# Stick-breaking scores moved from fp32 matmuls to three-pass float32r matmuls, with the q/k staging, gate-row buffers and waits rearranged

A Trainium2 kernel in raw Bass, reviewed for correctness before it was run.

## The reference

~~~python
import math
import jax, jax.numpy as jnp
from jax import lax
import numpy as np
D_MODEL = 1024
BATCH = 1
SEQ = 1024
DEPTH = 1
N_MEM = 256
MLSTM_HEADS = 4
MLSTM_HEAD_DIM = D_MODEL // 8
SB_HEADS = 4
SB_HEAD_DIM = D_MODEL // 16
MEM_HEADS = 4
MEM_HEAD_DIM = D_MODEL // 16
D_MLSTM = MLSTM_HEADS * MLSTM_HEAD_DIM
D_SB = SB_HEADS * SB_HEAD_DIM
D_MEMX = MEM_HEADS * MEM_HEAD_DIM
D_MIX = D_MLSTM + D_SB + D_MEMX
CONV_WIDTH = 4
CHUNK = 128
Q_BLOCK = 128
EPS = 1e-6
SPLIT_SIZES = (D_MLSTM,) * 5 + (MLSTM_HEADS, MLSTM_HEADS) + (D_SB,) * 4 + (D_MEMX,) * 2
D_IN = sum(SPLIT_SIZES)
kernel_name = "hybrid_mlstm_stickbreak_memxattn_layer"
def rmsnorm(x, g):
    xf = x.astype(jnp.float32)
    y = xf * lax.rsqrt(jnp.mean(xf * xf, axis=-1, keepdims=True) + EPS)
    return (y * g.astype(jnp.float32)).astype(x.dtype)
def head_rmsnorm(h, g):
    y = h * lax.rsqrt(jnp.mean(h * h, axis=-1, keepdims=True) + EPS)
    return y * g.astype(jnp.float32).reshape(h.shape[-2:])
def split_heads(a, n):
    return a.reshape(a.shape[:-1] + (n, a.shape[-1] // n))
def causal_dwconv(x, w, b):
    c = x.shape[-1]
    y = lax.conv_general_dilated(x, w[:, None, :], window_strides=(1,),
                                 padding=[(w.shape[0] - 1, 0)],
                                 dimension_numbers=("NWC", "WIO", "NWC"),
                                 feature_group_count=c)
    return y + b
def mlstm_chunkwise(q, k, v, i_pre, f_pre):
    B, S, H, d = q.shape
    nc = S // CHUNK
    k = k * (d ** -0.5)
    logf = jax.nn.log_sigmoid(f_pre)
    def chunks4(a):
        return a.reshape(B, nc, CHUNK, H, a.shape[-1]).transpose(1, 0, 3, 2, 4)
    def chunks3(a):
        return a.reshape(B, nc, CHUNK, H).transpose(1, 0, 3, 2)
    mask = jnp.tril(jnp.ones((CHUNK, CHUNK), dtype=bool))
    def step(carry, inp):
        C, n, m = carry
        qb, kb, vb, ib, fb = inp
        b = jnp.cumsum(fb, axis=-1)
        dmat = b[..., :, None] - b[..., None, :] + ib[..., None, :]
        dmat = jnp.where(mask, dmat, -jnp.inf)
        inter = b + m[..., None]
        m_t = jnp.maximum(inter, jnp.max(dmat, axis=-1))
        dexp = jnp.exp(dmat - m_t[..., None])
        inter_w = jnp.exp(inter - m_t)
        s = jnp.einsum("bhtd,bhsd->bhts", qb, kb) * dexp
        num = (jnp.einsum("bhts,bhse->bhte", s, vb)
               + inter_w[..., None] * jnp.einsum("bhtd,bhde->bhte", qb, C))
        den = jnp.sum(s, axis=-1) + inter_w * jnp.einsum("bhtd,bhd->bht", qb, n)
        h = num / jnp.maximum(jnp.abs(den), jnp.exp(-m_t))[..., None]
        b_last = b[..., -1]
        a_end = b_last[..., None] - b + ib
        m_new = jnp.maximum(b_last + m, jnp.max(a_end, axis=-1))
        w_end = jnp.exp(a_end - m_new[..., None])
        decay = jnp.exp(b_last + m - m_new)
        C_new = decay[..., None, None] * C + jnp.einsum("bhs,bhsd,bhse->bhde", w_end, kb, vb)
        n_new = decay[..., None] * n + jnp.einsum("bhs,bhsd->bhd", w_end, kb)
        return (C_new, n_new, m_new), h
    init = (jnp.zeros((B, H, d, v.shape[-1]), jnp.float32),
            jnp.zeros((B, H, d), jnp.float32),
            jnp.zeros((B, H), jnp.float32))
    _, hs = lax.scan(step, init, (chunks4(q), chunks4(k), chunks4(v), chunks3(i_pre), chunks3(logf)))
    return hs.transpose(1, 0, 3, 2, 4).reshape(B, S, H, v.shape[-1])
def stick_breaking_attention(q, k, v):
    B, S, H, d = q.shape
    scale = d ** -0.5
    outs = []
    for blk in range(S // Q_BLOCK):
        t0 = blk * Q_BLOCK
        t1 = t0 + Q_BLOCK
        qb, kb, vb = q[:, t0:t1], k[:, :t1], v[:, :t1]
        z = jnp.einsum("bthd,bshd->bhts", qb, kb) * scale
        strict = jnp.arange(t1)[None, :] < (t0 + jnp.arange(Q_BLOCK))[:, None]
        sp = jax.nn.softplus(z)
        log_beta = z - sp
        log_1m = jnp.where(strict, -sp, 0.0)
        suffix = lax.cumsum(log_1m, axis=3, reverse=True) - log_1m
        a = jnp.where(strict, jnp.exp(log_beta + suffix), 0.0)
        outs.append(jnp.einsum("bhts,bshd->bthd", a, vb))
    return jnp.concatenate(outs, axis=1)
def memory_cross_attention(q, k, v):
    scores = jnp.einsum("bthd,bmhd->bhtm", q, k) * (q.shape[-1] ** -0.5)
    p = jax.nn.softmax(scores, axis=-1)
    return jnp.einsum("bhtm,bmhd->bthd", p, v)
def setup_inputs(seed: int = 0) -> dict:
    key = jax.random.key(seed)
    ks = jax.random.split(key, 16)
    f32 = jnp.float32
    nrm = lambda k, s: jax.random.normal(k, s, f32)
    return {
        "x": nrm(ks[0], (BATCH, SEQ, D_MODEL)),
        "mem": nrm(ks[1], (BATCH, N_MEM, D_MODEL)),
        "g_pre": 1.0 + 0.05 * nrm(ks[2], (D_MODEL,)),
        "w_in": nrm(ks[3], (D_MODEL, D_IN)) * D_MODEL ** -0.5,
        "conv_w": nrm(ks[4], (CONV_WIDTH, 2 * D_MLSTM)) * CONV_WIDTH ** -0.5,
        "conv_b": 0.01 * nrm(ks[5], (2 * D_MLSTM,)),
        "i_bias": 0.1 * nrm(ks[6], (MLSTM_HEADS,)),
        "f_bias": jnp.linspace(3.0, 6.0, MLSTM_HEADS, dtype=f32) + 0.1 * nrm(ks[7], (MLSTM_HEADS,)),
        "g_mlstm_head": 1.0 + 0.05 * nrm(ks[8], (D_MLSTM,)),
        "g_sb_head": 1.0 + 0.05 * nrm(ks[9], (D_SB,)),
        "g_mem_head": 1.0 + 0.05 * nrm(ks[10], (D_MEMX,)),
        "g_mem": 1.0 + 0.05 * nrm(ks[11], (D_MODEL,)),
        "w_mem_kv": nrm(ks[12], (D_MODEL, 2 * D_MEMX)) * D_MODEL ** -0.5,
        "w_out": nrm(ks[13], (D_MIX, D_MODEL)) * D_MIX ** -0.5,
        "g_post": 1.0 + 0.05 * nrm(ks[14], (D_MODEL,)),
    }
def reference(x, mem, g_pre, w_in, conv_w, conv_b, i_bias, f_bias, g_mlstm_head, g_sb_head,
              g_mem_head, g_mem, w_mem_kv, w_out, g_post):
    f32 = jnp.float32
    dt = x.dtype
    B, S, _ = x.shape
    split_idx = [int(i) for i in np.cumsum(SPLIT_SIZES)[:-1]]
    for _layer in range(DEPTH):
        h = rmsnorm(x, g_pre)
        u = h @ w_in
        (q_m, k_m, v_m, o_m, z_m, i_m, f_m,
         q_s, k_s, v_s, z_s, q_c, z_c) = jnp.split(u, split_idx, axis=-1)
        qk = causal_dwconv(jnp.concatenate([q_m, k_m], axis=-1).astype(f32),
                           conv_w.astype(f32), conv_b.astype(f32))
        q_m2, k_m2 = jnp.split(jax.nn.silu(qk), 2, axis=-1)
        h_m = mlstm_chunkwise(split_heads(q_m2, MLSTM_HEADS), split_heads(k_m2, MLSTM_HEADS),
                              split_heads(v_m.astype(f32), MLSTM_HEADS),
                              i_m.astype(f32) + i_bias.astype(f32),
                              f_m.astype(f32) + f_bias.astype(f32))
        h_m = jax.nn.sigmoid(o_m.astype(f32)) * head_rmsnorm(h_m, g_mlstm_head).reshape(B, S, D_MLSTM)
        y_m = h_m * jax.nn.silu(z_m.astype(f32))
        h_s = stick_breaking_attention(split_heads(q_s.astype(f32), SB_HEADS),
                                       split_heads(k_s.astype(f32), SB_HEADS),
                                       split_heads(v_s.astype(f32), SB_HEADS))
        y_s = head_rmsnorm(h_s, g_sb_head).reshape(B, S, D_SB) * jax.nn.silu(z_s.astype(f32))
        kv = rmsnorm(mem, g_mem) @ w_mem_kv
        k_c, v_c = jnp.split(kv.astype(f32), 2, axis=-1)
        h_c = memory_cross_attention(split_heads(q_c.astype(f32), MEM_HEADS),
                                     split_heads(k_c, MEM_HEADS), split_heads(v_c, MEM_HEADS))
        y_c = head_rmsnorm(h_c, g_mem_head).reshape(B, S, D_MEMX) * jax.nn.silu(z_c.astype(f32))
        y = jnp.concatenate([y_m, y_s, y_c], axis=-1).astype(dt) @ w_out
        x = x + rmsnorm(y, g_post)
    return x
_drawn_inputs = setup_inputs
def setup_inputs(seed=0):
    import zlib
    import numpy as np
    out = dict(_drawn_inputs(seed))
    spreads = {}
    factors = {'conv_b': 21.575,
     'i_bias': 200.0,
     'g_mlstm_head': 15.199,
     'g_sb_head': 4.649,
     'g_mem_head': 4.639,
     'g_mem': 3.259}
    for name, (base, spread) in spreads.items():
        noise = np.random.default_rng([zlib.crc32(name.encode()), seed]).standard_normal(out[name].shape)
        drawn = base * np.exp(spread * noise) if base else spread * noise
        out[name] = __import__('jax').numpy.asarray(drawn.astype(out[name].dtype))
    for name, factor in factors.items():
        out[name] = (out[name] * factor).astype(out[name].dtype)
    return out
~~~

## The kernel before

This version passed the check below.

Parts that the change does not touch are left out, as marked.

~~~python
from contextlib import ExitStack
import concourse.bass as bass
from concourse import mybir
ALU = mybir.AluOpType
ACT = mybir.ActivationFunctionType
AX_X = mybir.AxisListType.X
F32 = mybir.dt.float32
F32R = mybir.dt.float32r
BF16 = mybir.dt.bfloat16
P = 128
S = 1024
D = 1024
KT = D // P
NT = S // P
HALF = 512
NM = 256
H = 4
DH = 128
DA = 64
CW = 4
VW = DH + 1
EPS = 1e-6
NEG = -1e30
C_QM, C_KM, C_VM, C_OM, C_ZM, C_IF = 0, 512, 1024, 1536, 2048, 2560
C_QS, C_KS, C_VS, C_ZS, C_QC, C_ZC = 2568, 2824, 3080, 3336, 3592, 3848
PT_CW, PT_CB, PT_GPRE, PT_GMEM, PT_GM, PT_GS, PT_GC, N_PT = 0, 32, 40, 48, 56, 60, 62, 64
T_KS, T_VS, T_ZS, T_SB, T_CONV, T_VM, T_OUT, T_END = 4, 8, 10, 12, 24, 32, 36, 44
G_KS, G_VS, G_ZS, G_SB, G_CONV, G_VM, G_END = 4, 12, 20, 24, 48, 64, 80
CR = 4
PARTS = 4
ROUNDS = NT // 2
# ... lines 32 to 51 left out
def hybrid_layer(nc, x, mem, g_pre, w_in, conv_w, conv_b, i_bias, f_bias, g_mlstm_head, g_sb_head,
# ... lines 53 to 58 left out
    NSEG = len(seg_index)
    assert NSEG % 2 == 0
    with ExitStack() as ctx:
        def sem(name):
            return ctx.enter_context(nc.semaphore(name))
# ... lines 64 to 70 left out
        def place(reg, name, shape, dt=F32):
# ... lines 72 to 77 left out
            return t
        def again(reg, back):
            return {"at": back, "end": reg["end"]}
        r_ht = region(2 * KT * S * 4)
# ... lines 82 to 84 left out
        r_w = region(3 * KT * 264 * 4)
        r_qc = region((2 * S + 2 * NM + 2 * H * DA) * 4)
        r_os = region(NT * H * DA * 4)
        r_wk = region(14 * 1024)
        r_c = {"at": at["next"], "end": nc.sbuf_top}
        b_yg, b_qk, b_vm, b_w, b_qc, b_os, b_wk = (r["at"] for r in (r_yg, r_qk, r_vm, r_w, r_qc, r_os, r_wk))
        ht_hi = place(r_ht, "ht_hi", [P, KT, S], F32R)
        ht_lo = place(r_ht, "ht_lo", [P, KT, S], F32R)
        yg = place(r_yg, "yg", [P, KT, S])
        xr = place(again(r_yg, b_yg), "xr", [P, NT, D])
        qkm = place(r_qk, "qkm", [P, KT, S])
        q = again(r_qk, b_qk)
        mt_hi = place(q, "mt_hi", [P, KT, NM], F32R)
        mt_lo = place(q, "mt_lo", [P, KT, NM], F32R)
        q = again(r_qk, b_qk)
        qk_s = place(q, "qk_s", [P, 4 * S])
        v_s = place(q, "v_s", [P, NT, H * DA])
        row_iw = place(q, "row_iw", [H, NT, P])
        row_e = place(q, "row_e", [H, NT, P])
        q = again(r_qk, b_qk)
        xt = place(q, "xt", [P, 2, D])
        ot = place(q, "ot", [P, 2, D])
        gpost = place(q, "gpost", [P, D])
        sq_out = place(q, "sq_out", [P, D])
        vm = place(r_vm, "vm", [P, NT * H * VW])
        vm4 = vm[:, :].rearrange("p (c h e) -> p c h e", c=NT, h=H)
        q = again(r_vm, b_vm)
        mraw = place(q, "mraw", [P, 2, D])
        q = again(r_vm, b_vm)
        row_a = place(q, "row_a", [H, NT, P])
        row_m = place(q, "row_m", [H, NT, P])
        row_b = place(q, "row_b", [H, NT, P])
        row_d = place(q, "row_d", [H, NT, P])
        q = again(r_vm, b_vm)
        beta = place(q, "beta", [P, 2, S])
        keep = place(q, "keep", [P, 2, S])
        q = again(r_vm, b_vm)
        cb = place(q, "cb", [P, 2, S + 3])
        sg = place(q, "sg", [P, 2, S])
        wraw = place(r_w, "wraw", [P, KT, 264])
        whi = place(r_w, "whi", [P, KT, 264], F32R)
        wlo = place(r_w, "wlo", [P, KT, 264], F32R)
        q_c = place(r_qc, "q_c", [P, 2, S])
        k_c = place(r_qc, "k_c", [P, 2, NM])
        v_c = place(r_qc, "v_c", [P, 2, H * DA])
        os_ = place(r_os, "os", [P, NT, H, DA])
        q = again(r_wk, b_wk)
        at_ = place(q, "at", [P, 2, HALF])
        ts = place(q, "ts", [P, 2, HALF])
        sq_in = place(again(r_wk, b_wk + 4096), "sq_in", [P, D])
        sq_odd_out = place(again(r_wk, b_wk + 8192), "sq_odd_out", [P, D])
        qz = place(q, "qz", [P, 2, 2, P])
        q = again(r_wk, b_wk)
        pc = place(q, "pc", [P, H, NM])
        pct = place(q, "pct", [P, 2 * HALF])
        sqc = place(q, "sqc", [P, 2 * H, DA])
        hnc = place(q, "hnc", [P, 2 * H, DA])
        qcz = place(q, "qcz", [P, H, P])
        q = again(r_wk, b_wk)
        dm = place(q, "dm", [P, 2, H, P])
        iwb = place(q, "iwb", [P, 2, H, P])
        sqm = place(q, "sqm", [P, H, P])
        q = again(r_os, b_os)
        y_first = [place(q, name, [P, KT, P], F32R) for name in ("y_first_hi", "y_first_lo")]
        q = again(r_qc, b_qc)
        kst = place(q, "kst", [P, 2, H, P])
        qs2 = place(q, "qs2", [P, 2, H, P])
# ... lines 152 to 193 left out
        rso = place(r_c, "rso", [P, 2])
        ps = ctx.enter_context(nc.psum_tensor("ps", [P, 8 * HALF], F32))
        def bank(b, n=HALF, off=0, parts=P):
            return ps[0:parts, b * HALF + off:b * HALF + off + n]
        s_par = sem("s_par")
        s_mem = [sem("s_mem0"), sem("s_mem1")]
        s_x = [sem(f"s_x{i}") for i in range(4)]
        s_raw = [sem("s_raw0"), sem("s_raw1")]
        s_gw = sem("s_gw")
        w_hi, w_lo = sem("w_hi"), sem("w_lo")
        gw_hi, gw_lo = sem("gw_hi"), sem("gw_lo")
        c_ready = sem("c_ready")
        pt_done, pt_ready = sem("pt_done"), sem("pt_ready")
        rs_ready = sem("rs_ready")
        xn_ready = sem("xn_ready")
        sq_odd = sem("sq_odd")
        tr_done = sem("tr_done")
        hi_done, lo_done = sem("hi_done"), sem("lo_done")
        pj_done = sem("pj_done")
        pj_free = [sem("pj_free0"), sem("pj_free1")]
        gt_ready = sem("gt_ready")
        rt_done = sem("rt_done")
        row_act, row_dve = sem("row_act"), sem("row_dve")
        ct_done, ct_free = sem("ct_done"), sem("ct_free")
        s_rows = [sem("s_rows0"), sem("s_rows1")]
        s_dec = sem("s_dec")
        zs_sig, zs_gate = sem("zs_sig"), sem("zs_gate")
        q_staged, z_ready, sg_ready = sem("q_staged"), sem("z_ready"), sem("sg_ready")
        kp_ready = sem("kp_ready")
        a_ready, t_ready, t_ev = sem("a_ready"), sem("t_ready"), sem("t_ev")
        av_done, o_ready, o_ev = sem("av_done"), sem("o_ready"), sem("o_ev")
# ... lines 225 to 259 left out
        class Chain:
            def __init__(self, eng, s):
                self.eng, self.s, self.n, self.it, self.per, self.base = eng, s, 0, None, 0, 0
            def __call__(self, ins):
                ins.then_inc(self.s, 1)
                self.n += 1
                self.eng.wait_ge(self.s, self.n if self.it is None else self.it * self.per + self.n)
            def loop(self, it, per, first=0):
                self.n -= first * per
                self.it, self.per, self.base = it, per, self.n
            def end(self, end):
                assert self.n - self.base == self.per
                self.n, self.it = self.base + self.per * end, None
        block = ctx.enter_context(nc.Block())
        @block.sync
        def _(sp):
# ... lines 276 to 314 left out
            for row in range(2):
                sp.wait_ge(s_rows[row], 16)
            sp.dma_start(dec[:, :, :].rearrange("p h (c o) -> p (h c) o", o=1),
                         bass.AP(rows_dram.tensor, H * S + P - 1, [[0, P], [P, H * NT], [1, 1]]),
                         allow_slow_non_contiguous=True).then_inc(s_dec, 16)
            sp.wait_ge(w_lo, T_OUT)
            for a in range(2):
# ... lines 322 to 362 left out
            for half, added, count in ((1, ot_ready, after(0, NT - 1)), (0, ot_last, 1)):
                sp.wait_ge(added, count)
                cols_ = slice(HALF * half, HALF * half + HALF)
                sp.dma_start(out[0][S - P:S, cols_], ot[:, 1, cols_]).then_inc(s_out[1], 16)
            for a in range(2):
                sp.wait_ge(s_out[a], 16 * (ROUNDS + 1 + a))
        @block.gpsimd
        def _(pool):
# ... lines 371 to 389 left out
            pool.affine_select(out=maskd[:, :], in_=maskd[:, :], compare_op=ALU.is_ge, fill=NEG, base=0,
                               pattern=[[1, P]], channel_multiplier=-1).then_inc(c_ready, 1)
            def low(n, slot, dst=None, col=None):
                pool.wait_ge(w_hi, n + 1)
                raw = wraw[:, :, P * slot:P * slot + P]
                if dst is None:
                    hi, lo = whi[:, :, P * slot:P * slot + P], wlo[:, :, P * slot:P * slot + P]
                else:
                    hi, lo = ht_hi[:, :, col], ht_lo[:, :, col]
                pool.tensor_tensor(lo, raw, hi.bitcast(F32), ALU.subtract).then_inc(w_lo, 1)
            def low_by_dve(n, count):
                pool.wait_ge(w_lo, n)
                pool.wait_ge(dve_low, count)
                pool.sem_inc(w_lo, 1)
            for n in range(T_VS):
                low(n, n % 2)
            pool.wait_ge(gw_hi, 1)
            pool.tensor_tensor(wlo[:, :, 256:264], wraw[:, :, 256:264], whi[:, :, 256:264].bitcast(F32),
                               ALU.subtract).then_inc(gw_lo, 1)
            low(T_VS, 0)
            low_by_dve(T_VS + 1, 1)
            for n in range(T_ZS, T_SB):
                low(n, n % 2)
            pool.wait_ge(lo_done, 24)
            for half in range(2):
                pool.wait_ge(pj_free[half], G_VS // 2)
            with pool.Fori(0, 2) as hp:
                for what, j, part in order:
                    if what == "scores" and j % 2 == 0:
                        i = j // 2
                        pool.wait_ge(z_ready, after(hp * 16, 2 * i - 3))
                        pool.tensor_tensor(qz[:, i % 2, :, :],
                                           qk_s[:, bass.ds(hp * S + i * P, P)].unsqueeze(1).broadcast_to([P, 2, P]),
                                           own[:, :].unsqueeze(2).broadcast_to([P, 2, P]), ALU.mult).then_inc(q_staged, 1)
                    if what == "proj" and j % 2 == 1 and part == PARTS - 1:
                        low(T_SB + hp * 6 + j // 2, (j // 2) % 2)
            with pool.Fori(0, 4) as it:
                for a in range(2):
                    low(T_CONV + it * 2 + a, a)
            pool.wait_ge(pj_free[0], G_CONV // 2)
            pool.wait_ge(pj_free[1], G_CONV // 2)
            pool.wait_ge(av_done, after(0, 2 * NSEG - 1))
            pool.memset(r8[:, :], 1.0)
            for b in range(NT):
                pool.wait_ge(sc_done, after(0, b - 1))
                for m in range(2):
                    c = pool.tensor_tensor(qcz[:, 2 * m:2 * m + 2, :],
                                           q_c[:, m, P * b:P * b + P].unsqueeze(1).broadcast_to([P, 2, P]),
                                           own[:, :].unsqueeze(2).broadcast_to([P, 2, P]), ALU.mult)
                c.then_inc(qc_staged, 1)
                if b == 0:
                    for a in range(2):
# ... lines 442 to 447 left out
            def stage(c0, a):
# ... lines 449 to 451 left out
                pool.tensor_tensor(kst[:, b, :, :], qkm[:, H:2 * H, tok],
                                   ones[:, :, :].broadcast_to([P, H, P]), ALU.mult).then_inc(k_staged, 1)
                pool.wait_ge(s_nm[b], c0 * 8 + 16 * (a // 2 + 1))
                pool.tensor_tensor(dm[:, b, :, :], dm[:, b, :, :],
                                   maskd[:, :].unsqueeze(1).broadcast_to([P, H, P]), ALU.add).then_inc(nm_masked, 1)
                pool.wait_ge(s_iw[b], c0 * 8 + 16 * (a // 2 + 1))
                pool.wait_ge(n_done, after(c0, a - 2))
# ... lines 459 to 479 left out
        def _(pe):
            LOW = 2 * KT
            WEIGHTS_STAY = [(0, i, k) for k in range(KT) for i in range(2)] + [(1, 0, k) for k in range(KT)]
            WEIGHTS_MOVE = [(i, 0, k) for k in range(KT) for i in range(2)] + [(0, 1, k) for k in range(KT)]
            def product(dst, stat, move, passes, lo, first=0, end=3 * KT, before=None):
                for n in range(first, end):
                    i, j, k = passes[n]
                    if n == LOW and lo is not None:
                        pe.wait_ge(w_lo, lo)
                    if before is not None and n % 2 == 0 and n < LOW:
                        before(k)
# ... lines 491 to 493 left out
            htp, wp, mtp = (ht_hi, ht_lo), (whi, wlo), (mt_hi, mt_lo)
            def feature_group(slot, half, lo, part=None, b=None, before=None):
                size = 3 * KT // PARTS
                first, end = (0, 3 * KT) if part is None else (size * part, size * (part + 1))
                return product(bank(half if b is None else b), lambda i, k: wp[i][:, k, P * slot:P * slot + P],
                               lambda j, k: htp[j][:, k, half * HALF:half * HALF + HALF],
                               WEIGHTS_STAY, lo, first, end, before)
            def token_group(tt, b, n, lo, src=htp):
                return product(bank(b, n), lambda i, k: src[i][:, k, P * tt:P * tt + P],
                               lambda j, k: wp[j][:, k, 0:n], WEIGHTS_MOVE, lo)
# ... lines 504 to 518 left out
            for n in range(2):
                pe.wait_ge(w_hi, n + 1)
                product(bank(n, NM), lambda i, k: wp[i][:, k, P * n:P * n + P], lambda j, k: mtp[j][:, k, :],
                        WEIGHTS_STAY, n + 1, before=None if n else (lambda k: pe.wait_ge(lo_done, k + 1))
                        ).then_inc(pj_done, 1)
            def turn_half(h2, first=0, end=KT):
                for k in range(first, end):
                    turn_group(8 + 8 * h2 + k, range(4 * h2, 4 * h2 + 4), xr, k)
# ... lines 527 to 529 left out
            for n in range(2):
                pe.wait_ge(pj_free[n], 1)
                token_group(n, n, NM, 4, mtp).then_inc(pj_done, 1)
            pe.wait_ge(xn_ready, 10)
            turn_half(1, 0, 6)
            for g in range(4):
                half, a = g // 2, g % 2
                if half == 0:
                    pe.wait_ge(w_hi, T_KS + a + 1)
                pe.wait_ge(pj_free[a], G_KS // 2 + half)
                feature_group(a, half, T_KS + a + 1 if half == 0 else None, b=a,
                              before=(lambda k: pe.wait_ge(lo_done, 8 + 8 * half + k + 1)) if a == 0 else None
                              ).then_inc(pj_done, 1)
                if g == 0:
                    turn_half(1, 6, KT)
            for a in range(2):
                pe.wait_ge(w_hi, T_KS + 2 + a + 1)
                for half in range(2):
                    pe.wait_ge(pj_free[half], G_KS // 2 + 2 + a)
                    feature_group(a, half, T_KS + 2 + a + 1).then_inc(pj_done, 1)
            pe.wait_ge(w_hi, T_ZS)
            pe.wait_ge(gw_lo, 1)
            for tt in range(NT):
                pe.wait_ge(pj_free[tt % 2], G_VS // 2 + tt // 2)
                token_group(tt, tt % 2, 264, T_ZS).then_inc(pj_done, 1)
            pe.wait_ge(gt_ready, NT)
# ... lines 556 to 566 left out
            for a in range(2):
                pe.wait_ge(w_hi, T_ZS + a + 1)
                for half in range(2):
                    pe.wait_ge(pj_free[half], G_ZS // 2 + a)
                    for part in range(PARTS):
                        if a == half == 1 and part == PARTS - 1:
# ... lines 573 to 576 left out
            with pe.Fori(0, 2) as hp:
                for what, j, part in order:
                    if what == "proj":
                        tile, half = j // 2, j % 2
                        if part == 0:
                            if half == 0:
                                pe.wait_ge(w_hi, hp * 6 + (T_SB + tile + 1))
                            pe.wait_ge(pj_free[half], hp * 6 + (G_SB // 2 + tile))
                        last = feature_group(tile % 2, half, hp * 6 + (T_SB + tile + 1), part)
                        if part == PARTS - 1:
                            last.then_inc(pj_done, 1)
                        continue
                    i, hh = j // 2, j % 2
                    if what == "scores":
                        n = P * (i + 1)
                        pe.wait_ge(q_staged, after(hp * 8, i))
                        pe.wait_ge(sg_ready, after(hp * 16, j - 2))
                        for lo in range(0, n, HALF):
                            w = min(HALF, n - lo)
                            pe.matmul(bank(2 + 2 * hh + lo // HALF, w), qz[:, i % 2, hh, :],
                                      qk_s[:, bass.ds(hp * S + (2 * S + lo), w)], start=True, stop=(lo + w < n))
                        pe.matmul(bank(2 + 2 * hh + i // 4, P, P * (i % 4)), identb[:, :], maskb[:, :],
                                  start=False, stop=True).then_inc(z_ready, 1)
                    elif what == "turn":
                        g = seg_index[(j, part)]
                        pe.wait_ge(a_ready, after(hp * 16, j))
                        pe.wait_ge(t_ev, after(hp * NSEG, g - 1))
                        for s_ in range(4 * part, min(4 * part + 4, i + 1)):
                            last = pe.transpose(bank(6, P, P * (s_ % 4)), beta[:, hh, P * s_:P * s_ + P], ident[:, :])
                        last.then_inc(t_ready, 1)
                    else:
                        g = seg_index[(j, part)]
                        pe.wait_ge(t_ev, after(hp * NSEG, g))
                        if part == 0:
                            pe.wait_ge(o_ev, after(hp * 16, j - 1))
                        for s_ in range(4 * part, min(4 * part + 4, i + 1)):
# ... lines 613 to 616 left out
            with pe.Fori(0, 4) as it:
                for a in range(2):
                    pe.wait_ge(w_hi, it * 2 + (T_CONV + a + 1))
                    for half in range(2):
                        pe.wait_ge(pj_free[half], it * 2 + (G_CONV // 2 + a))
                        feature_group(a, half, it * 2 + (T_CONV + a + 1)).then_inc(pj_done, 1)
            def v_group(n):
                if n % NT == 0:
                    pe.wait_ge(w_hi, T_VM + 2 * (n // NT) + 2)
                pe.wait_ge(pj_free[n % 2], G_VM // 2 + n // 2)
                token_group(n % NT, n % 2, 256, T_VM + 2 * (n // NT) + 2).then_inc(pj_done, 1)
            def turn_out(b):
# ... lines 629 to 668 left out
            for half in range(2):
                pe.wait_ge(pj_free[half], G_END // 2)
            def m_scores(c0, a):
                pe.wait_ge(k_staged, after(c0, a))
# ... lines 673 to 744 left out
        def _(act):
            start(act, "act")
            chain = Chain(act, self_act)
            def func(dst, src, f, **kw):
                return act.activation(dst, src, f, **kw)
            act.preload_act_table_set("natural_log_exp_and_others")
            act.wait_ge(c_ready, 1)
            def high(n, slot, half_n, freed, col=None):
                act.wait_ge(s_raw[slot], half_n * 16 + 16)
                act.wait_ge(pj_done, freed)
                dst = whi[:, :, P * slot:P * slot + P] if col is None else ht_hi[:, :, col]
                func(dst, wraw[:, :, P * slot:P * slot + P], ACT.Copy).then_inc(w_hi, 1)
            def rms(tiles, src, at0, landed=None):
                for i, t in enumerate(tiles):
# ... lines 759 to 764 left out
            act.wait_ge(pt_done, 1)
            func(pt[:, :], bank(7, N_PT), ACT.Copy).then_inc(pt_ready, 1)
            def split_high(n, dst, width, g):
                act.wait_ge(tr_done, n + 1)
                func(dst, bank(2 + n % 6, width), ACT.Copy, scale=g).then_inc(hi_done, 1)
            act.wait_ge(pt_ready, 1)
            for k in range(KT):
                split_high(k, mt_hi[:, k, :], NM, pt[:, PT_GMEM + k:PT_GMEM + k + 1])
                if k % 4 == 3:
                    n = k // 4
                    act.wait_ge(s_raw[n], 16)
                    func(whi[:, :, P * n:P * n + P], wraw[:, :, P * n:P * n + P], ACT.Copy).then_inc(w_hi, 1)
            def x_rms(i):
                act.wait_ge(s_x[i], 16)
# ... lines 779 to 785 left out
                               pt[:, PT_GPRE + k:PT_GPRE + k + 1])
            x_rms(0)
            x_rms(1)
            x_high(0, range(0, 4))
            high(2, 0, 1, 1)
            high(3, 1, 1, 2)
            x_high(0, range(4, KT))
            x_rms(2)
            x_rms(3)
            high(4, 0, 2, 4)
            high(5, 1, 2, 4)
            act.wait_ge(s_gw, 16)
            func(whi[:, :, 256:264], wraw[:, :, 256:264], ACT.Copy).then_inc(gw_hi, 1)
            def sb_copy(g, tile, half, b):
                act.wait_ge(pj_done, g + 1)
                func(qk_s[:, tile * S + half * HALF:tile * S + half * HALF + HALF], bank(b), ACT.Copy
                     ).then_inc(pj_free[b], 1)
            x_high(1, range(0, 6))
            sb_copy(G_KS, 0, 0, 0)
            x_high(1, range(6, KT))
            sb_copy(G_KS + 1, 1, 0, 1)
            sb_copy(G_KS + 2, 0, 1, 0)
            high(T_KS + 2, 0, T_KS // 2 + 1, G_KS + 3)
            high(T_KS + 3, 1, T_KS // 2 + 1, G_KS + 4)
            sb_copy(G_KS + 3, 1, 1, 1)
            for a in range(2):
                sb_copy(G_KS + 4 + 2 * a, 2 + a, 0, 0)
                high(T_VS + a, a, T_VS // 2, G_KS + 4 + 2 * a + 2)
                sb_copy(G_KS + 5 + 2 * a, 2 + a, 1, 1)
            for a in range(2):
                high(T_ZS + a, a, T_ZS // 2, G_ZS)
            act.wait_ge(rt_done, 1)
# ... lines 818 to 820 left out
            def raw_gate(n):
                a, half = n // 2, n % 2
                act.wait_ge(pj_done, G_ZS + n + 1)
                func(yg[:, 4 + a, HALF * half:HALF * half + HALF], bank(half), ACT.Copy).then_inc(pj_free[half], 1)
            raw_gate(0)
            act.wait_ge(row_dve, 1)
# ... lines 827 to 832 left out
            act.wait_ge(row_dve, 16)
            func(flat(row_iw), flat(row_iw), ACT.Exp).then_inc(row_act, 1)
            act.wait_ge(row_dve, 17)
            act.dma_start(rows_dram[0].rearrange("h (c t) -> h c t", c=NT), row_m[:, :, :]).then_inc(s_rows[0], 16)
            act.wait_ge(row_act, 5)
            act.dma_start(rows_dram[1].rearrange("h (c t) -> h c t", c=NT), row_iw[:, :, :]).then_inc(s_rows[1], 16)
            act.wait_ge(ct_done, 1)
            func(cols[:, 0, :], bank(6, NT * H), ACT.Copy)
# ... lines 841 to 843 left out
            act.preload_act_table_set("sigmoid_and_others")
            act.wait_ge(s_rows[0], 16)
            with act.Fori(0, 2) as hp:
                for what, j, part in order:
                    if what == "scores":
# ... lines 849 to 854 left out
                        z = ps[:, (2 + 2 * hh) * HALF:(2 + 2 * hh) * HALF + n]
                        func(keep[:, hh, 0:n], z, ACT.Sigmoid, scale=-(DA ** -0.5)).then_inc(kp_ready, 1)
                        func(beta[:, hh, 0:n], z, ACT.Sigmoid, scale=DA ** -0.5).then_inc(sg_ready, 1)
                    if what == "proj" and part == PARTS - 1:
                        tile, half = j // 2, j % 2
# ... lines 860 to 862 left out
                        if tile < 2:
                            func(ygf[:, bass.ds(hp * (2 * S) + (tile * S + half * HALF), HALF)], bank(half), ACT.Sigmoid
                                 ).then_inc(pj_free[half], 1)
                        elif tile < 4:
                            act.wait_ge(ts_free, after(hp * 4, j - 4 - 2))
                            func(ts[:, half, :], bank(half), ACT.Sigmoid).then_inc(gs_ready, 1)
                        elif tile == 4:
                            func(ygf[:, bass.ds(hp * S + (6 * S + half * HALF), HALF)], bank(half), ACT.Sigmoid
                                 ).then_inc(gs_ready, 1)
                        if half == 1:
                            high(None, tile % 2, hp * 3 + (T_SB + tile + 2) // 2, hp * 12 + (G_SB + j + 1))
            for n in range(4):
                a, half = n // 2, n % 2
                act.wait_ge(pj_free[half], G_ZS // 2 + a + 1)
                if n < 2:
                    act.wait_ge(ts_free, after(0, 2 * 4 - 1))
                else:
                    act.wait_ge(zs_gate, n - 1)
                func(ts[:, n % 2, :], yg[:, 4 + a, HALF * half:HALF * half + HALF], ACT.Sigmoid).then_inc(zs_sig, 1)
            act.wait_ge(s_rows[1], 16)
            act.wait_ge(cb_zero, 1)
            with act.Fori(0, 4) as it:
                for a in range(2):
                    m = it * 2 + a
                    for half in range(2):
                        act.wait_ge(pj_done, it * 4 + (G_CONV + 2 * a + half + 1))
                        act.wait_ge(cv_sum, after(it * 2, a - 2))
                        func(cb[:, a, 3 + HALF * half:3 + HALF * half + HALF], bank(half), ACT.Copy
                             ).then_inc(pj_free[half], 1)
                    high(None, a, it + (T_CONV // 2 + 1), it * 4 + (G_CONV + 2 * a + 2))
                    for half in range(2):
                        act.wait_ge(pj_free[half], it * 2 + (G_CONV // 2 + a + 1))
                    qk = qkm[:, :, :].rearrange("p m t -> p (m t)")[:, bass.ds(m * S, S)]
                    func(qk, cb[:, a, 3:3 + S], ACT.Identity, bias=pt[:, bass.ds(m + PT_CB, 1)],
                         scale=pt[:, bass.ds(m + (PT_CW + 3 * KT), 1)]).then_inc(cv_first, 1)
# ... lines 898 to 909 left out
            def v_copy(n):
                u, tt = n // NT, n % NT
                act.wait_ge(pj_done, G_VM + n + 1)
                func(vm4[:, tt, 2 * u:2 * u + 2, 0:DH],
                     bank(n % 2, 2 * DH).rearrange("p (a e) -> p a e", a=2), ACT.Copy).then_inc(pj_free[n % 2], 1)
            def decays(c0, a):
                b = a % 2
# ... lines 917 to 924 left out
            for b in range(NT):
                v_copy(2 * b)
                act.wait_ge(pt2_done, after(0, b))
                act.wait_ge(oc_done, after(0, b - 1))
                func(pct[:, HALF:2 * HALF], bank(5), ACT.Copy).then_inc(pa_ev, 1)
                if b < NT - 1:
                    v_copy(2 * b + 1)
# ... lines 932 to 984 left out
            def y_high(reg, a):
                act.wait_ge(yo_done, after(reg * 2, a - 2))
                func(y_first[0][:, :, :] if a == 0 else whi[:, :, P:2 * P], yg[:, :, bass.ds(reg * 256 + a * P, P)],
                     ACT.Copy).then_inc(y_hi, 1)
            y_high(0, 0)
            chunk_round(NT - 2, ROUNDS - 1 + T_OUT // 2, final=True)
# ... lines 991 to 1015 left out
        def _(dve):
# ... lines 1017 to 1051 left out
            for n in range(2):
                dve.wait_ge(pj_done, n + 1)
                dve.tensor_copy(k_c[:, n, :], bank(n, NM)).then_inc(pj_free[n], 1)
            x_low(0)
            squares(2)
            squares(3)
            scale(3, xr, 4, 4)
            scale(4, xr, 6, 6)
            for n in range(2):
                dve.wait_ge(pj_done, n + 3)
                dve.tensor_copy(v_c[:, n, :], bank(n, NM)).then_inc(pj_free[n], 1)
            x_low(1)
            def low(n):
                dve.wait_ge(w_hi, n + 1)
                dve.tensor_tensor(wlo[:, :, P:2 * P], wraw[:, :, P:2 * P], whi[:, :, P:2 * P].bitcast(F32),
                                  ALU.subtract).then_inc(dve_low, 1)
            low(T_VS + 1)
            for tt in range(NT):
                dve.wait_ge(pj_done, G_VS + tt + 1)
                dve.tensor_copy(gt[:, tt, :], bank(tt % 2, 8, 256)).then_inc(gt_ready, 1)
                dve.tensor_copy(v_s[:, tt, :], bank(tt % 2, 256)).then_inc(pj_free[tt % 2], 1)
            step = Chain(dve, row_dve)
            flat = lambda r: r[:, :, :].rearrange("h c t -> h (c t)")
            dve.wait_ge(row_act, 2)
            step(dve.scalar_tensor_tensor(out=flat(row_b), in0=flat(row_m), scalar=-1.0, in1=flat(row_m),
                                          op0=ALU.mult, op1=ALU.max))
            step(dve.memset(flat(row_d), 1.0))
            step(dve.memset(row_d[:, :, 0:1], 0.0))
            step(dve.memset(flat(row_e), 0.0))
            dve.wait_ge(row_act, 4)
            step(dve.scalar_tensor_tensor(out=flat(row_m), in0=flat(row_m), scalar=0.0, in1=flat(row_b),
                                          op0=ALU.min, op1=ALU.subtract))
            step(dve.tensor_tensor_scan(flat(row_b), flat(row_d), flat(row_m), 0.0, ALU.mult, ALU.add))
            step(dve.tensor_tensor(flat(row_a), flat(row_a), flat(row_b), ALU.subtract))
            step(dve.tensor_copy(bl_[:, :], row_b[:, :, P - 1]))
            step(dve.tensor_copy(row_e[:, 1:NT, 0], bl_[:, 0:NT - 1]))
            step(dve.tensor_tensor_scan(flat(row_m), flat(row_e), flat(row_a), 0.0, ALU.add, ALU.max))
            step(dve.tensor_copy(ml[:, :], row_m[:, :, P - 1]))
            step(dve.memset(mp[:, 0:1], 0.0))
            step(dve.tensor_tensor(mp[:, 1:NT], bl_[:, 0:NT - 1], ml[:, 0:NT - 1], ALU.add))
            step(dve.tensor_tensor(row_d[:, :, :], row_a[:, :, :], ml[:, :].unsqueeze(2).broadcast_to([H, NT, P]),
                                   ALU.subtract))
            step(dve.scalar_tensor_tensor(out=flat(row_b), in0=flat(row_b), scalar=-1.0, in1=flat(row_m),
                                          op0=ALU.mult, op1=ALU.subtract))
            step(dve.tensor_tensor(row_iw[:, :, :], mp[:, :].unsqueeze(2).broadcast_to([H, NT, P]), row_m[:, :, :],
                                   ALU.subtract))
            step(dve.tensor_scalar(flat(row_m), flat(row_m), -1.0, None, ALU.mult))
            with dve.Fori(0, 2) as hp:
                chain.loop(hp, 16 + 4)
                ygf = yg[:, :, :].rearrange("p m t -> p (m t)")
                def shares(j):
                    hh, n = j % 2, P * (j // 2 + 1)
                    dve.wait_ge(kp_ready, after(hp * 16, j))
                    chain(dve.tensor_tensor_scan(keep[:, hh, n - 1::-1], keep[:, hh, n - 1::-1], keep[:, hh, n - 1::-1],
                                                 1.0, ALU.mult, ALU.bypass))
                    dve.wait_ge(sg_ready, after(hp * 16, j))
                    dve.tensor_tensor(beta[:, hh, 0:n - 1], beta[:, hh, 0:n - 1], keep[:, hh, 1:n], ALU.mult
                                      ).then_inc(a_ready, 1)
                def gates(j):
                    tile, half = j // 2, j % 2
                    if tile in (2, 3):
                        dve.wait_ge(gs_ready, after(hp * 6, j - 4))
                        m = hp * 2 + (tile - 2)
                        chain(dve.scalar_tensor_tensor(out=ts[:, half, :], in0=bank(half),
                                                       scalar=pt[:, bass.ds(m + PT_GM, 1)], in1=ts[:, half, :],
# ... lines 1117 to 1120 left out
                    elif tile == 4:
                        dve.wait_ge(gs_ready, after(hp * 6, j - 4))
                        y = ygf[:, bass.ds(hp * S + (6 * S + half * HALF), HALF)]
                        dve.scalar_tensor_tensor(out=y, in0=bank(half), scalar=pt[:, bass.ds(hp + PT_GC, 1)], in1=y,
                                                 op0=ALU.mult, op1=ALU.mult).then_inc(pj_free[half], 1)
                    elif tile == 5:
                        dve.wait_ge(pj_done, hp * 12 + (G_SB + j + 1))
                        dve.tensor_copy(q_c[:, :, :].rearrange("p m t -> p (m t)")[
                            :, bass.ds(hp * S + half * HALF, HALF)], bank(half)).then_inc(pj_free[half], 1)
                late = None
                for what, j, part in order:
# ... lines 1132 to 1143 left out
                    if what == "values" and (i < 4 or part == 1):
# ... lines 1145 to 1148 left out
                        dve.tensor_copy(os_[:, :, :, :].rearrange("p i h e -> p (i h e)")[
                            :, bass.ds(hp * (2 * DA) + (i * H * DA + hh * DA), DA)], bank(7, DA)).then_inc(o_ev, 1)
                    if what == "proj" and part == PARTS - 1:
                        if late is not None:
# ... lines 1153 to 1197 left out
            for b in range(NT):
# ... lines 1199 to 1218 left out
                dve.tensor_tensor(hnc[:, H:2 * H, :], bank(6, H * DA).rearrange("p (h e) -> p h e", h=H),
                                  cf8[:, H:2 * H].unsqueeze(2).broadcast_to([P, H, DA]), ALU.mult).then_inc(hn_ready, 1)
            dve.wait_ge(pj_done, G_END)
            chain(dve.memset(cst[:, :, :], 0.0))
# ... lines 1223 to 1311 left out
_INS = ["x", "mem", "g_pre", "w_in", "conv_w", "conv_b", "i_bias", "f_bias", "g_mlstm_head", "g_sb_head",
        "g_mem_head", "g_mem", "w_mem_kv", "w_out", "g_post"]
def kernel(**inputs):
# ... lines 1315 to 1320 left out
    for name in _INS:
        a = _np.ascontiguousarray(inputs[name])
        arrays[f"in_{name}_dram"] = a
        args.append(nc.dram_tensor(f"in_{name}_dram", a.shape, _mybir.dt.from_np(a.dtype), kind="ExternalInput").ap())
    args.append(nc.dram_tensor("out_dram", (1, S, D), _mybir.dt.float32, kind="ExternalOutput").ap())
    args.append(nc.dram_tensor("rows_dram", (2, H, S), _mybir.dt.float32, kind="Internal").ap())
# ... lines 1327 to 1330 left out
~~~

## The change

The stick-breaking scores stop using plain fp32 matmuls. K is stored as a float32r high part, copied from PSUM by ScalarE, plus a low remainder computed by VectorE. GpSimd masks Q per head and splits it the same way, and TensorE accumulates hi·hi, hi·lo and lo·hi before adding the mask. To make room, `row_iw` and `row_e` move from the q/k region to the work region under `at` and `ts`, and the wait guarding the `row_iw` store moves to VectorE.

~~~diff
--- before.py
+++ after.py
@@ -96,12 +96,12 @@
         q = again(r_qk, b_qk)
         mt_hi = place(q, "mt_hi", [P, KT, NM], F32R)
         mt_lo = place(q, "mt_lo", [P, KT, NM], F32R)
         q = again(r_qk, b_qk)
-        qk_s = place(q, "qk_s", [P, 4 * S])
+        q_s = place(q, "q_s", [P, 2 * S])
+        k_s_hi = place(q, "k_s_hi", [P, 2 * S], F32R)
+        k_s_lo = place(q, "k_s_lo", [P, 2 * S], F32R)
         v_s = place(q, "v_s", [P, NT, H * DA])
-        row_iw = place(q, "row_iw", [H, NT, P])
-        row_e = place(q, "row_e", [H, NT, P])
         q = again(r_qk, b_qk)
         xt = place(q, "xt", [P, 2, D])
         ot = place(q, "ot", [P, 2, D])
         gpost = place(q, "gpost", [P, D])
@@ -132,9 +132,13 @@
         at_ = place(q, "at", [P, 2, HALF])
         ts = place(q, "ts", [P, 2, HALF])
         sq_in = place(again(r_wk, b_wk + 4096), "sq_in", [P, D])
         sq_odd_out = place(again(r_wk, b_wk + 8192), "sq_odd_out", [P, D])
-        qz = place(q, "qz", [P, 2, 2, P])
+        qf = place(q, "qf", [P, 2, P])
+        qz = [place(q, name, [P, 2, 2, P], F32R) for name in ("qz_hi", "qz_lo")]
+        q = again(r_wk, b_wk)
+        row_iw = place(q, "row_iw", [H, NT, P])
+        row_e = place(q, "row_e", [H, NT, P])
         q = again(r_wk, b_wk)
         pc = place(q, "pc", [P, H, NM])
         pct = place(q, "pct", [P, 2 * HALF])
         sqc = place(q, "sqc", [P, 2 * H, DA])
@@ -205,8 +209,9 @@
         c_ready = sem("c_ready")
         pt_done, pt_ready = sem("pt_done"), sem("pt_ready")
         rs_ready = sem("rs_ready")
         xn_ready = sem("xn_ready")
+        ks_high = sem("ks_high")
         sq_odd = sem("sq_odd")
         tr_done = sem("tr_done")
         hi_done, lo_done = sem("hi_done"), sem("lo_done")
         pj_done = sem("pj_done")
@@ -413,17 +418,22 @@
             pool.wait_ge(lo_done, 24)
             for half in range(2):
                 pool.wait_ge(pj_free[half], G_VS // 2)
             with pool.Fori(0, 2) as hp:
+                chain.loop(hp, 16)
                 for what, j, part in order:
                     if what == "scores" and j % 2 == 0:
                         i = j // 2
                         pool.wait_ge(z_ready, after(hp * 16, 2 * i - 3))
-                        pool.tensor_tensor(qz[:, i % 2, :, :],
-                                           qk_s[:, bass.ds(hp * S + i * P, P)].unsqueeze(1).broadcast_to([P, 2, P]),
-                                           own[:, :].unsqueeze(2).broadcast_to([P, 2, P]), ALU.mult).then_inc(q_staged, 1)
+                        for dst in (qf[:, :, :], qz[0][:, i % 2, :, :]):
+                            chain(pool.tensor_tensor(
+                                dst, q_s[:, bass.ds(hp * S + i * P, P)].unsqueeze(1).broadcast_to([P, 2, P]),
+                                own[:, :].unsqueeze(2).broadcast_to([P, 2, P]), ALU.mult))
+                        pool.tensor_tensor(qz[1][:, i % 2, :, :], qf[:, :, :], qz[0][:, i % 2, :, :].bitcast(F32),
+                                           ALU.subtract).then_inc(q_staged, 1)
                     if what == "proj" and j % 2 == 1 and part == PARTS - 1:
                         low(T_SB + hp * 6 + j // 2, (j // 2) % 2)
+            chain.end(2)
             with pool.Fori(0, 4) as it:
                 for a in range(2):
                     low(T_CONV + it * 2 + a, a)
             pool.wait_ge(pj_free[0], G_CONV // 2)
@@ -592,10 +602,12 @@
                         pe.wait_ge(q_staged, after(hp * 8, i))
                         pe.wait_ge(sg_ready, after(hp * 16, j - 2))
                         for lo in range(0, n, HALF):
                             w = min(HALF, n - lo)
-                            pe.matmul(bank(2 + 2 * hh + lo // HALF, w), qz[:, i % 2, hh, :],
-                                      qk_s[:, bass.ds(hp * S + (2 * S + lo), w)], start=True, stop=(lo + w < n))
+                            for a, b in ((0, 0), (0, 1), (1, 0)):
+                                pe.matmul(bank(2 + 2 * hh + lo // HALF, w), qz[a][:, i % 2, hh, :],
+                                          (k_s_hi, k_s_lo)[b][:, bass.ds(hp * S + lo, w)], start=(a == b == 0),
+                                          stop=(a == 1 and lo + w < n))
                         pe.matmul(bank(2 + 2 * hh + i // 4, P, P * (i % 4)), identb[:, :], maskb[:, :],
                                   start=False, stop=True).then_inc(z_ready, 1)
                     elif what == "turn":
                         g = seg_index[(j, part)]
@@ -797,10 +809,13 @@
             act.wait_ge(s_gw, 16)
             func(whi[:, :, 256:264], wraw[:, :, 256:264], ACT.Copy).then_inc(gw_hi, 1)
             def sb_copy(g, tile, half, b):
                 act.wait_ge(pj_done, g + 1)
-                func(qk_s[:, tile * S + half * HALF:tile * S + half * HALF + HALF], bank(b), ACT.Copy
-                     ).then_inc(pj_free[b], 1)
+                cols_ = slice(tile % 2 * S + half * HALF, tile % 2 * S + half * HALF + HALF)
+                if tile < 2:
+                    func(q_s[:, cols_], bank(b), ACT.Copy).then_inc(pj_free[b], 1)
+                else:
+                    func(k_s_hi[:, cols_], bank(b), ACT.Copy).then_inc(ks_high, 1)
             x_high(1, range(0, 6))
             sb_copy(G_KS, 0, 0, 0)
             x_high(1, range(6, KT))
             sb_copy(G_KS + 1, 1, 0, 1)
@@ -878,9 +893,8 @@
                     act.wait_ge(ts_free, after(0, 2 * 4 - 1))
                 else:
                     act.wait_ge(zs_gate, n - 1)
                 func(ts[:, n % 2, :], yg[:, 4 + a, HALF * half:HALF * half + HALF], ACT.Sigmoid).then_inc(zs_sig, 1)
-            act.wait_ge(s_rows[1], 16)
             act.wait_ge(cb_zero, 1)
             with act.Fori(0, 4) as it:
                 for a in range(2):
                     m = it * 2 + a
@@ -1064,8 +1078,13 @@
             def low(n):
                 dve.wait_ge(w_hi, n + 1)
                 dve.tensor_tensor(wlo[:, :, P:2 * P], wraw[:, :, P:2 * P], whi[:, :, P:2 * P].bitcast(F32),
                                   ALU.subtract).then_inc(dve_low, 1)
+            for n in range(4):
+                b, cols_ = n % 2, slice(HALF * n, HALF * n + HALF)
+                dve.wait_ge(ks_high, n + 1)
+                dve.tensor_tensor(k_s_lo[:, cols_], bank(b), k_s_hi[:, cols_].bitcast(F32), ALU.subtract
+                                  ).then_inc(pj_free[b], 1)
             low(T_VS + 1)
             for tt in range(NT):
                 dve.wait_ge(pj_done, G_VS + tt + 1)
                 dve.tensor_copy(gt[:, tt, :], bank(tt % 2, 8, 256)).then_inc(gt_ready, 1)
@@ -1095,8 +1114,9 @@
                                           op0=ALU.mult, op1=ALU.subtract))
             step(dve.tensor_tensor(row_iw[:, :, :], mp[:, :].unsqueeze(2).broadcast_to([H, NT, P]), row_m[:, :, :],
                                    ALU.subtract))
             step(dve.tensor_scalar(flat(row_m), flat(row_m), -1.0, None, ALU.mult))
+            dve.wait_ge(s_rows[1], 16)
             with dve.Fori(0, 2) as hp:
                 chain.loop(hp, 16 + 4)
                 ygf = yg[:, :, :].rearrange("p m t -> p (m t)")
                 def shares(j):
~~~

## The check

The check is the build for the chip, then a run in the instruction-level simulator with its race detector on. The run must end, and the outputs must be finite and agree with the reference within bounds. The ways it can end:

A. it passes
B. a data race: two accesses to the same memory (SBUF, PSUM or DRAM) that nothing orders, a PSUM bank conflict among them
C. a semaphore race: a wait that different increments can meet, or an increment or clear that is not ordered with a wait and can change what the wait sees
D. deadlock or hang: instructions wait on each other for ever, whether the build finds the cycle, the simulator stops, or the run times out
E. NaN or inf turns up in an output or on the way
F. wrong values: finite, but they differ from the reference by more than the check allows
G. a read of memory that was never written or still holds another tile's data, or an access out of bounds
H. the build refuses the kernel: no space, an operand or instruction that the hardware rules do not allow, or a check of the builder such as low-precision accumulation
I. the chip stops the program with an error

## The review, before the run

**Space.** The q/k region must hold `qkm`, 32 KiB per partition. `q_s`, `k_s_hi`, `k_s_lo` and `v_s` take 8 KiB each and fill it exactly. In the 14 KiB work region, `at` and `ts` take 8 KiB, `qf` 1 KiB and the two `qz` tiles 4 KiB, so 13 KiB in all. `row_iw` lies exactly under `at` and `row_e` under `ts`.

**`k_s_hi` and `k_s_lo`.** ScalarE calls `sb_copy` in the order tile 2 half 0, tile 2 half 1, tile 3 half 0, tile 3 half 1. VectorE's n = 0..3 uses bank `n % 2` and columns `HALF * n`, which match. VectorE waits `ks_high >= n + 1`, so the two reads of one bank are ordered and the high part is complete. The subtract takes one PSUM input and one SBUF input, which is allowed.

**`pj_free`.** Each bank gets 2 increments from the memory groups, 2 from the q copies and now 2 from VectorE. That makes 6 = `G_VS // 2`, the value PE and Pool wait for. PE's groups for a = 1 need 5, which n = 0 and n = 1 supply. ScalarE's `high(T_VS + 1, ...)` needs `pj_done` 12. That depends only on n = 0 and 1, whose `ks_high` increments precede it in ScalarE order. VectorE's `low(T_VS + 1)` now follows n = 3, but nothing needed for n = 3 waits on `dve_low`. There is no cycle. Successive increments of one `pj_free` are causally ordered through PE groups.

**Reads in the pair loop.** PE passed `pj_free >= 6` before the loop. That orders both k halves through ScalarE, `ks_high` and VectorE. Pool's wait on both banks covers `q_s`.

**Older data under the new tiles.** `q_s` and `k_s_hi` cover `mt_hi` and `mt_lo`. PE last reads those in groups 3 and 4, and `sb_copy` waits `pj_done >= 5`.

**Rows under `at` and `ts`.** The `row_iw` store is issued after `row_act >= 5`. VectorE appears to be the evacuator of `at`, since the visible ScalarE loop has no turn branch. It now waits `s_rows[1] >= 16` before the loop. Its 17 row steps are already issued by then, so this cannot deadlock. `row_e` is last read in the visible code at step 10, and ScalarE waits `row_dve` 17 before it writes `ts`. The wait removed before the convolution guarded an overlap with `qkm` that no longer exists.

**Scores.** `start` is true only for (0,0) of each segment. `stop` is true at (1,0), except in the last segment, which the mask matmul closes. Its bank `2 + 2*hh + i//4` is that last segment's bank. `hp * S + lo + w` stays within 2S.

**Pool chain.** Eight blocks with two chained writes give 16 per trip, matching `chain.loop(hp, 16)` and `chain.end(2)`. Both `qf` and the high part are complete before the subtract. `q_staged` still rises 8 per trip. Counted from the start value of `z_ready`, the wait for hp*16 + 2i - 2 frees the `qz` slot of block i-2, and the next trip starts at 14 and 16. Pool's `chain` must be defined in left-out lines; the constant setup there probably has one.

**Least trust: `qf`.** It has one buffer. Block i-1's final subtract reads it and only raises `q_staged`. Block i rewrites it after a wait that covers only block i-2. This is a write after a read on the same engine. By the Trainium skill's GPSIMD Engine Reference, each core finishes its own 16 partitions of one instruction before it starts the next. Both instructions use the same partitions per core, so the order holds physically. Only a detector that ignores program order for such a pair would object.

**Numerics.** Only lo·lo is dropped, as in the projections, and the remainders are taken against the rounded highs. Pool and VectorE already write float32r tiles.

Chances: A 66, B 18, C 2, D 3, E 1, F 4, G 1, H 5, I 0.

Forecast: A

## The result

The version failed with a data race.

~~~text
RaceCondition: Single-core race (core 0)
WRITE(qf_85) without proper synchronization with prior op READ(qf_85) which is Pool instruction #36, but this WRITE is only synchronized with Pool instructions through #35.
Prior Instruction I-554 :  PL TensorTensor wait:S[self_pool]>=R[Pool_tmp_551] out=[dt.float32r@qz_lo_87_set:[[512, 128], [1, 256]]] in=[dt.float32@qf_85_set:[[256, 128], [1, 256]], dt.float32@qz_hi_86_set:[[512, 128], [1, 256]]] op=AluOpType.subtract  update:S[q_staged]++1
Current Instruction I-558 :  PL TensorTensor out=[dt.float32@qf_85_set:[[256, 128], [1, 256]]] in=[dt.float32@q_s_56_set:R[Pool_tmp_563][[2048, 128], [0, 2], [1, 128]], dt.float32@own_117_set:[[2, 128], [1, 2], [0, 128]]] op=AluOpType.mult  update:S[self_pool]++1
~~~

## The repair

A later version passed the same check. Against the failing version:

~~~diff
--- before.py
+++ after.py
@@ -127,19 +127,19 @@
         q_c = place(r_qc, "q_c", [P, 2, S])
         k_c = place(r_qc, "k_c", [P, 2, NM])
         v_c = place(r_qc, "v_c", [P, 2, H * DA])
         os_ = place(r_os, "os", [P, NT, H, DA])
         q = again(r_wk, b_wk)
         at_ = place(q, "at", [P, 2, HALF])
         ts = place(q, "ts", [P, 2, HALF])
         sq_in = place(again(r_wk, b_wk + 4096), "sq_in", [P, D])
         sq_odd_out = place(again(r_wk, b_wk + 8192), "sq_odd_out", [P, D])
-        qf = place(q, "qf", [P, 2, P])
+        qf = place(q, "qf", [P, 2, 2, P])
         qz = [place(q, name, [P, 2, 2, P], F32R) for name in ("qz_hi", "qz_lo")]
         q = again(r_wk, b_wk)
         row_iw = place(q, "row_iw", [H, NT, P])
         row_e = place(q, "row_e", [H, NT, P])
         q = again(r_wk, b_wk)
         pc = place(q, "pc", [P, H, NM])
         pct = place(q, "pct", [P, 2 * HALF])
         sqc = place(q, "sqc", [P, 2 * H, DA])
         hnc = place(q, "hnc", [P, 2 * H, DA])
@@ -418,23 +418,24 @@
             pool.wait_ge(lo_done, 24)
             for half in range(2):
                 pool.wait_ge(pj_free[half], G_VS // 2)
             with pool.Fori(0, 2) as hp:
                 chain.loop(hp, 16)
                 for what, j, part in order:
                     if what == "scores" and j % 2 == 0:
                         i = j // 2
                         pool.wait_ge(z_ready, after(hp * 16, 2 * i - 3))
-                        for dst in (qf[:, :, :], qz[0][:, i % 2, :, :]):
-                            chain(pool.tensor_tensor(
-                                dst, q_s[:, bass.ds(hp * S + i * P, P)].unsqueeze(1).broadcast_to([P, 2, P]),
-                                own[:, :].unsqueeze(2).broadcast_to([P, 2, P]), ALU.mult))
-                        pool.tensor_tensor(qz[1][:, i % 2, :, :], qf[:, :, :], qz[0][:, i % 2, :, :].bitcast(F32),
+                        chain(pool.tensor_tensor(
+                            qf[:, i % 2, :, :], q_s[:, bass.ds(hp * S + i * P, P)].unsqueeze(1).broadcast_to([P, 2, P]),
+                            own[:, :].unsqueeze(2).broadcast_to([P, 2, P]), ALU.mult))
+                        chain(pool.tensor_tensor(qz[0][:, i % 2, :, :], qf[:, i % 2, :, :],
+                                                 ones[:, :, :].broadcast_to([P, 2, P]), ALU.mult))
+                        pool.tensor_tensor(qz[1][:, i % 2, :, :], qf[:, i % 2, :, :], qz[0][:, i % 2, :, :].bitcast(F32),
                                            ALU.subtract).then_inc(q_staged, 1)
                     if what == "proj" and j % 2 == 1 and part == PARTS - 1:
                         low(T_SB + hp * 6 + j // 2, (j // 2) % 2)
             chain.end(2)
             with pool.Fori(0, 4) as it:
                 for a in range(2):
                     low(T_CONV + it * 2 + a, a)
             pool.wait_ge(pj_free[0], G_CONV // 2)
             pool.wait_ge(pj_free[1], G_CONV // 2)
~~~

## Which parts matter

Each of these was run through the same check:

- only the part of the repair at lines 136 to 136 (from `qf = place(q, "qf", [P, 2, P])`) of the failing version: was refused by the build ("AssertionError: tensor_tensor free size mismatch: AP[0] has 512 elements per partition, AP[1] has 256 elements per partition /   line 1347, in kernel: hybrid_layer(nc, *args) /   line 374, in hybrid_layer: @block.gpsimd")
- only the part of the repair at lines 427 to 431 (from `for dst in (qf[:, :, :], qz[0][:, i % 2, :, :]):`) of the failing version: was refused by the build ("IndexError: too many indices for AP: access pattern is 3-dimensional, but 4 were indexed /   line 1348, in kernel: hybrid_layer(nc, *args) /   line 374, in hybrid_layer: @block.gpsimd")

## Why

**The fault.** `qf` has one buffer, placed as `[P, 2, P]`, and every score block rewrites it. In each block Pool issues three instructions:

- a multiply into `qf[:, :, :]`, chained;
- a multiply into `qz[0][:, i % 2, :, :]`, chained;
- a subtract that reads `qf` and writes `qz[1][:, i % 2, :, :]`. This one ends in `.then_inc(q_staged, 1)`, and Pool does not wait for it.

The chain raises `self_pool` and makes Pool wait, so Pool knows that both multiplies have finished. The subtract raises only `q_staged`. PE waits on that semaphore, but in the lines shown Pool does not.

The next block starts with `pool.wait_ge(z_ready, after(hp * 16, 2 * i - 3))` and then writes `qf` again. `after` is defined in left-out lines. Read as base + index + 1, and counted from the start value of `z_ready`, the wait is for `hp * 16 + 2 * i - 2`. That covers both heads of block i-2. PE had waited on `q_staged` for block i-2 before those scores, so the subtract of block i-2 is proven complete. The subtract of block i-1 is not. For i = 1 on the first trip that count is 0, and the wait covers no scores.

The message says the same. The prior operation is Pool #36, a subtract that reads `qf` and carries `wait:S[self_pool]`. The current operation writes `qf`, and Pool is synchronized only through #35. That fits the chained multiply into `qz_hi` just before the subtract.

In the version before, the masked Q went straight into `qz`, which has two slots by `i % 2`, so a wait reaching back two blocks was enough. The new temporary kept that wait but had one slot.

**The repair.** `qf` becomes `[P, 2, 2, P]` and is indexed `qf[:, i % 2, :, :]` in its write and its reads. Apart from chained instructions, the `qf` write of block i then meets, among the accesses to `qf`, only the subtract of block i-2, which the existing `z_ready` wait covers. Across trips, counted the same way, with i = 0 the wait is for 14, which covers block 6. With i = 1 it is for 16, which covers block 7. The space still fits: 8 KiB for `at` and `ts`, 2 KiB for `qf` and 4 KiB for the `qz` tiles make the region's 14 KiB exactly.

This supplies a semaphore order for every pair on a slot. It does not merely hide the report.

**What the part runs decide.** Neither part builds alone. The new shape without the new indexing gives a free-size mismatch of 512 against 256, and the new indexing without the new shape gives too many indices. The shape and the `i % 2` index therefore belong together.

The second part also computes `qz_hi` from `qf` times `ones` in place of a second product of `q_s` and `own`. By the code this has no bearing on the race, because the chain already ordered that instruction. No run isolates it. Keeping the old loop with `qf[:, i % 2, :, :]` as destination and in the subtract should also pass (not run). So should keeping one buffer and making Pool wait on `q_staged` for block i-1 before the `qf` write (not run).

**Not settled.** The lines defining `order` and Pool's earlier instructions are left out, so the report cannot be tied to a block or trip. A `low` call between two blocks may order some pairs indirectly. That is not shown either.

## On a chip

Probably only the checker objects: both instructions cover the same 128 partitions, and by the Trainium skill's GPSIMD Engine Reference each Q7 core works on its own 16 partitions and starts the next instruction only when it has finished its share of the last. That page's measured hazard is a read of partitions that a different core wrote, which does not occur here. No chip run of this write after a read is shown.

## The review in hindsight

The review named the cause and then chose another letter. Under "Least trust" it said of block i-1's subtract that it "reads it and only raises `q_staged`", and that block i writes after "a wait that covers only block i-2". That is the tool's report.

The sentence "Only a detector that ignores program order for such a pair would object" is true, and the detector of this check did object. The step that went wrong is the weight put on it: with B at 18, the review took it as likely, without evidence, that the detector accepts program order between two instructions of one engine. An argument about Q7 cores answers what the silicon does, not what the check accepts.

The code pointed the other way. `Chain.__call__` raises a semaphore and then does `self.eng.wait_ge` on the same engine. The new Pool code chains its multiplies before the subtract, although per core they too stay on the same partitions. A kernel that pays for such waits on Pool suggests that program order alone is not credited, and the subtract is the one instruction of the three without such a wait. That should have moved the weight from A at 66 to B.

The other counts stand: the repaired version passes with the bank, `pj_free`, row and score logic unchanged.

## What to carry to other kernels

When a change adds a temporary between existing stages, count its slots against the distance that the existing wait proves. A wait reaching back two blocks by itself leaves a one-slot buffer open; for a two-slot buffer, check that it covers every earlier access to the slot. Check the last reader on the same engine as well: this race detector did not credit program order on Pool for a write after a read, so a read that signals only a semaphore for another engine is not proven finished for the next write until the writing engine is synchronized through that read, by a wait or an explicit drain. Keep the question of harm on silicon apart from the question of whether the check accepts the code.
